# A change to a kernel

A Trainium2 kernel in raw Bass. Each change is traced through the code before it is run; then its result is given, and at the end why.

## The inputs

From the reference program:

~~~python
D_MODEL = 2048
BATCH = 1
SEQ = 256
DEPTH = 1
HEAD_DIM = 128
N_HEADS_DSA = 8
N_HEADS_MOBA = 8
KV_LATENT = 256
IDX_HEADS = 16
IDX_DIM = 64
DSA_TOPK_MAX = 256
MOBA_BLOCK = 256
MOBA_TOPK_MAX = 3
N_MEM = 256
N_HEADS_MEM = 4
D_FF = -(-8 * D_MODEL // (3 * 256)) * 256
ATTN_Q_BLOCK = 128
MOBA_Q_BLOCK = 64
DSA_WIDTH = N_HEADS_DSA * HEAD_DIM
MOBA_WIDTH = N_HEADS_MOBA * HEAD_DIM
MEM_WIDTH = N_HEADS_MEM * HEAD_DIM
SPLIT_SIZES = (DSA_WIDTH, KV_LATENT, IDX_HEADS * IDX_DIM, IDX_DIM, IDX_HEADS,
               MOBA_WIDTH, MOBA_WIDTH, MOBA_WIDTH, D_MODEL, D_MODEL)
IN_WIDTH = sum(SPLIT_SIZES)
ALPHA = (2.0 * DEPTH) ** 0.25
BETA = (8.0 * DEPTH) ** -0.25
LN_EPS = 1e-5
D_MIX = D_MODEL
D_FOURIER = D_MIX // 2
N_FOURIER_GROUPS = 4
FOURIER_GROUP = D_FOURIER // N_FOURIER_GROUPS
D_MLSTM = D_MIX - D_FOURIER
N_MLSTM_HEADS = 4
HEAD_V = D_MLSTM // N_MLSTM_HEADS
HEAD_QK = HEAD_V // 2
D_QK = N_MLSTM_HEADS * HEAD_QK
N_GATES = 4 * N_MLSTM_HEADS
CHUNK = 64
def setup_inputs(seed=0):
    out = dict(first_inputs(seed))
    for name, value in second_inputs(seed + 1).items():
        if name != "x":
            out[name + "_2"] = value
    return out
def setup_inputs(seed=0):
    import zlib
    import numpy as np
    out = dict(_drawn_inputs(seed))
    spreads = {}
    factors = {'b_gate': 8.0,
     'kv_norm_g': 8.0,
     'idx_k_norm_g': 8.0,
     'idx_k_norm_b': 8.0,
     'norm1_w_2': 8.0,
     'mlstm_norm_w_2': 28.144,
     'norm2_w_2': 8.0,
     'b_conv_2': 8.0,
     'norm_f_w_2': 7.681}
    for name, (base, spread) in spreads.items():
        noise = np.random.default_rng([zlib.crc32(name.encode()), seed]).standard_normal(out[name].shape)
        drawn = base * np.exp(spread * noise) if base else spread * noise
        out[name] = __import__('jax').numpy.asarray(drawn.astype(out[name].dtype))
    for name, factor in factors.items():
        out[name] = (out[name] * factor).astype(out[name].dtype)
    return out
~~~

## The kernel

This version passes the check below. Parts that the changes do not touch are left out, as marked.

~~~python
from contextlib import ExitStack
import numpy as np
import concourse.bass as bass
from concourse import mybir
F32 = mybir.dt.float32
F32R = mybir.dt.float32r
BF16 = mybir.dt.bfloat16
I32 = mybir.dt.int32
ALU = mybir.AluOpType
ACT = mybir.ActivationFunctionType
AX_X = mybir.AxisListType.X
P = 128
S = 256
T = S // P
D = 2048
KT = D // P
HD = 128
# ... lines 18 to 24 left out
FT = FF // P
# ... lines 26 to 38 left out
def skew(n, kt):
    return SKEW[n][min(kt, len(SKEW[n]) - 1)] // 4
def block_of(x, n, kt):
    first = S * kt + skew(n, kt)
    return x[:, first:first + S]
# ... lines 44 to 64 left out
SRC, _ = starts(WIDE)
COL, NCOL = starts(COLS)
SIZE = dict(WIDE)
# ... lines 68 to 73 left out
        self.eng, self.sem, self.n, self.i, self.per = eng, sem, 0, None, 0
    def mark(self, ins):
        ins.then_inc(self.sem, 1)
        self.n += 1
    def wait(self):
        self.eng.wait_ge(self.sem, at(self.n, self.i, self.per))
# ... lines 80 to 84 left out
def at(first, i=None, per=0):
    return first if i is None else i * per + first
def two_blocks(nc, x, xt, memt, stream, w_ada, cols, ln_cols, rows, ln_g, ln_b, norm_f, c_row, gate_bias, dft, out, max_store, gate_store):
    with ExitStack() as ctx:
        def sem(name):
            return ctx.enter_context(nc.semaphore(name))
        place = [16512]
        def sb(name, shape, dt=F32, offset=None):
            here = place[0] if offset is None else offset
            if offset is None:
# ... lines 95 to 102 left out
        xhi = sb("xhi", [P, KT * S + 128 // 4], F32R)
# ... lines 104 to 189 left out
        modulated = sb("modulated", [P, 2, 512], F32, at_pool + 16384)
# ... lines 191 to 218 left out
        ps = ctx.enter_context(nc.psum_tensor("ps", [P, 8, 512], F32))
# ... lines 220 to 253 left out
        hi_ready = sem("hi_ready")
        lo_ready = sem("lo_ready")
# ... lines 256 to 271 left out
        xT_done = sem("xT_done")
        xhi_ready = sem("xhi_ready")
        xlo_ready = sem("xlo_ready")
        shi_ready = sem("shi_ready")
        slo_ready = sem("slo_ready")
        var_ready = sem("var_ready")
        rstd_ready = sem("rstd_ready")
        mean_ready = sem("mean_ready")
        sq_ready = sem("sq_ready")
        ln_cols_landed = sem("ln_cols_landed")
        bank_done = sem("bank_done")
        ahead_hi = sem("ahead_hi")
        ahead_lo = sem("ahead_lo")
        added = sem("added")
        gated_ready = sem("gated_ready")
        shift_ready = sem("shift_ready")
        edge_sq = sem("edge_sq")
        edge_var = sem("edge_var")
        edge_root = sem("edge_root")
        normed = [sem(f"normed{t}") for t in range(T)]
        chunk_ready = [sem(f"chunk_ready{t}") for t in range(T)]
        scale_ready = sem("scale_ready")
        offset_ready = sem("offset_ready")
        weighted = sem("weighted")
        first_weighted = sem("first_weighted")
        mem_scaled = sem("mem_scaled")
        mem_rows_ready = sem("mem_rows_ready")
        res_ready = sem("res_ready")
# ... lines 300 to 306 stand in the diff
        ck_squared = sem("ck_squared")
        ck_ready = sem("ck_ready")
        kn_ready = sem("kn_ready")
        small_T = sem("small_T")
        ckhi_ready = sem("ckhi_ready")
        cklo_ready = sem("cklo_ready")
        ki_ready = sem("ki_ready")
        idx_done = sem("idx_done")
        idx_relu = sem("idx_relu")
        idx_added = sem("idx_added")
        qv_ready = sem("qv_ready")
        att_free = sem("att_free")
        att_scores = sem("att_scores")
        att_max = sem("att_max")
        att_exp = sem("att_exp")
        att_p = sem("att_p")
        att_T = sem("att_T")
        att_pT_ready = sem("att_pT_ready")
        att_o = sem("att_o")
        att_ohi = sem("att_ohi")
        sig_ready = sem("sig_ready")
        merged_ready = sem("merged_ready")
        m_scores = sem("m_scores")
        m_max = sem("m_max")
        m_exp = sem("m_exp")
        m_p = sem("m_p")
# ... lines 333 to 372 left out
        dve_order = sem("dve_order")
        def through(g, half=2):
# ... lines 375 to 383 left out
        def _(sp):
# ... lines 385 to 401 left out
            with sp.Fori(0, G // 4 - 1) as i:
                for s in range(4):
                    sp.wait_ge(lo_ready, at(2 * s + 2, i, 8))
                    sp.dma_start(raw[s][:], stream[at(s + 4, i, 4)]).then_inc(raw_landed[s], 16)
            for g in range(G // 4 * 4, G):
                sp.wait_ge(lo_ready, 2 * (g - 4) + 2)
# ... lines 408 to 503 left out
        def _(act):
# ... lines 505 to 508 left out
            def upper(g, i=None, per=0, halves=(0, 1), slot_of=None):
                if g >= G:
                    return
                for half in halves:
                    h = 2 * g + half
                    if g < 3 and half == 0 and i is None:
                        act.wait_ge(first_half_landed[g], 16)
                    elif g < 3 or half == 0:
                        act.wait_ge(raw_landed[g % 4], at(16 * (g // 4 + 1), i, 4 * per))
                    if slot_of is not None:
                        act.wait_ge(weights_used, 2 * slot_of + half + 1)
                    elif h >= 4:
                        act.wait_ge(weights_used, at(h - 3, i, 2 * per))
                    act.activation(whi[:, h % 4], raw[g % 4][:, 1024 * half:1024 * half + 1024], ACT.Copy)\
                       .then_inc(hi_ready, 1)
            def x_first_upper(b):
                if b in xT_landed:
                    act.wait_ge(xT_landed[b], 16)
                act.activation(blocks_of(xhi, 1, b), xT[:, 2 * b:2 * b + 2], ACT.Copy).then_inc(xhi_ready, 1)
            def x_upper(n, b0=0, b1=8, bank=0):
                for b in range(b0, b1):
                    act.wait_ge(xT_done, 8 * (n - 2) + b + 1)
                    act.activation(blocks_of(xhi, n, b), ps[:, bank + b].rearrange("p (k t) -> p k t", k=2), ACT.Copy)\
                       .then_inc(xhi_ready, 1)
            def x_upper_scaled(n, b, scale, shift):
                if b % 2 == 0:
                    act.wait_ge(xT_done, 8 * (n - 2) + b + 1)
                    if b >= 2:
                        act.wait_ge(xlo_ready, 8 * (n - 1) + b - 1)
                    for f in range(2):
                        k = 2 * b + f
                        order.mark(act.activation(modulated[:, 0, S * f:S * f + S], ps[:, 4 + b % 4, S * f:S * f + S], ACT.Identity,
                                                  bias=shift[:, k:k + 1], scale=scale[:, k:k + 1]))
                    order.wait()
                else:
                    act.wait_ge(odd_modulated, 4 * (n - 3) + b // 2 + 1)
                act.activation(blocks_of(xhi, n, b), modulated[:, b % 2].rearrange("p (k t) -> p k t", k=2), ACT.Copy)\
                   .then_inc(xhi_ready, 1)
            def edge_square(e, t, k):
                act.wait_ge(added, 8 * e + 4 * t + k + 1)
                if e < 2 and k == 0:
                    act.wait_ge(shift_ready, 2 * e + t + 1)
                act.activation(ps[:, 4 * t + k], res[:, t, cut(k)], ACT.Square, bias=shift_of(t) if e < 2 else 0.0,
                               accum_out=square_sums(t, k, 1)).then_inc(edge_sq, 1)
            def edge_squares(e, t, k0=0, k1=4):
                for k in range(k0, k1):
                    edge_square(e, t, k)
            def normed_squares(t):
                for k in range(4):
                    act.wait_ge(normed[t], k + 1)
                    act.activation(ps[:, 4 * t + k], res[:, t, cut(k)], ACT.Square, accum_out=square_sums(t, k, 1))\
                       .then_inc(edge_sq, 1)
            def centred_rows():
                act.wait_ge(offset_ready, 1)
                for k in range(4):
                    act.activation(res[:, 0, cut(k)], res[:, 0, cut(k)], ACT.Identity, bias=offset_of(0), scale=scale_of(0))\
                       .then_inc(chunk_ready[0], 1)
            def scaled_rows(count):
                act.wait_ge(scale_ready, count)
                for k in range(4):
                    act.activation(xn[:, 0, cut(k)], res[:, 0, cut(k)], ACT.Copy, scale=scale_of(0)).then_inc(chunk_ready[0], 1)
            def root(t, count):
                act.wait_ge(edge_var, count)
                act.activation(root_of(t), spread(t), ACT.Sqrt, scale=4.0).then_inc(edge_root, 1)
            def second_upper_of_next(g):
# ... lines 574 to 590 stand in the diff
            def upper_of_next(g):
                upper(g, halves=(0,), slot_of=g - 4)
            def second_squares(e, g):
                edge_squares(e, 1, 0, 2)
                upper_of_next(g)
                edge_squares(e, 1, 2, 3)
                second_upper_of_next(g)
                edge_squares(e, 1, 3, 4)
            def first_chunk(n, g, scale, shift):
                first_uppers(n, scale, shift)
                upper(g + 1)
                for b in range(2, 8):
                    x_upper_scaled(n, b, scale, shift)
                    upper(g + (b + 2) // 2, halves=(b % 2,))
            def read_out(c, g, dst, func=ACT.Copy, half=2, i=None, per=0):
                act.wait_ge(weights_used, at(through(g, half), i, 2 * per))
                if i is not None:
                    params_in_place()
                act.activation(dst, pair(c), func).then_inc(pair_read[c % 2], 1)
            def read_out_rows(c, g, dst, func=ACT.Copy, half=2):
                act.wait_ge(weights_used, through(g, half))
                act.activation(dst, ps[:, 2 * (c % 2):2 * (c % 2) + 2, :], func).then_inc(pair_read[c % 2], 1)
            def tiles4(tensor, k0):
                return tensor[:, k0:k0 + 4].rearrange("p k t -> p (k t)")
            g0 = AT["latent"]
            def first_tile_upper(k):
                return act.activation(whi[:, 0, FEW * k:FEW * k + FEW], raw[0][:, FEW * k:FEW * k + FEW], ACT.Copy)
# ... lines 618 to 622 left out
            first_tile_upper(2).then_inc(hi_ready, 1)
# ... lines 624 to 645 left out
            act.activation(ckhi[:].rearrange("p c t -> p (c t)"), ps[:, 4], ACT.Copy).then_inc(ckhi_ready, 1)
            act.wait_ge(small_T, 2)
            act.activation(kiT[:], ps[:, 5, 0:S], ACT.Copy).then_inc(ki_ready, 1)
# ... lines 649 to 656 left out
            for n in range(8):
                g = AT["v_moba"] + n
                upper(g + 1)
                for h in (2 * n, 2 * n + 1):
# ... lines 661 to 663 left out
                    act.activation(idx_r[:, h % 2], ps[:, 4 + h % 4], ACT.Relu, scale=IDX_DIM ** -0.5).then_inc(idx_relu, 1)
# ... lines 665 to 683 left out
            for head in range(HEADS):
                g, q = g0 + 2 * head, head % 4
                for j in range(2):
                    act.activation(qs[:, j], qk[:, 8 * j + head], ACT.Copy).then_inc(qv_ready, 1)
                    act.activation(vs[:, j], vall[:, :, 1024 * j + HD * head:1024 * j + HD * head + HD], ACT.Copy)\
                       .then_inc(qv_ready, 1)
                upper(g + 1)
                for j in range(2):
                    for t, (k0, k1) in enumerate(((0, 128), (128, 384))):
                        act.wait_ge(att_max, 4 * head + 2 * j + t + 1)
                        act.activation(att_e[:, j, k0:k1], att_s[:, j, k0:k1], ACT.Exp, bias=misc(8 + 2 * j + t),
                                       accum_out=misc(12 + 2 * j + t)).then_inc(att_exp, 1)
                upper(g + 2)
                for j in range(2):
                    act.wait_ge(att_T, 2 * head + j + 1)
                    act.activation(att_pT[:, j], ps[:, 6 + j, 0:384], ACT.Copy).then_inc(att_pT_ready, 1)
# ... lines 700 to 703 left out
            def gate(n, src, c, i):
# ... lines 705 to 707 left out
                for m in range(4):
                    ins = act.activation(sig[:, n, S * m:S * m + S], src(m), ACT.Sigmoid,
                                         bias=col[:, bass.ds(at(COL["b_gate"] + KT * n + u + m, i, 8), 1)])
# ... lines 711 to 720 left out
            def wide_start(name, n_ln=None, gamma=gamma, beta=beta):
                act.wait_ge(weights_used, through(AT[name] - 1))
                if n_ln is not None:
# ... lines 724 to 728 left out
            def first_turn(src, hi=shi):
                for s in range(4):
                    act.activation(hi[:, s], src[:, s], ACT.Copy).then_inc(shi_ready, 1)
            def later_turns(name, src, n0, turns, hi=shi):
                g0 = AT[name] + 4 * n0
                def turn(i):
                    for s in range(4):
                        act.activation(hi[:, s], src[:, at(4 * n0 + s, i, 4)], ACT.Copy).then_inc(shi_ready, 1)
# ... lines 737 to 742 left out
            def more_upper(name, s, halves=(0, 1)):
                g = AT[name] + SIZE[name] - 4 + s
                act.wait_ge(raw_landed[g % 4], 16 * (g // 4 + 1))
                for half in halves:
                    act.activation(more_hi[name][:, 2 * (s - 1) + half], raw[g % 4][:, 1024 * half:1024 * half + 1024], ACT.Copy)\
                       .then_inc(hi_ready, 1)
# ... lines 749 to 751 left out
            def last_turn(name, src, n0, hi=shi):
                last = AT[name] + SIZE[name] - 1
                def source(s):
                    act.activation(hi[:, s], src[:, 4 * n0 + s], ACT.Copy).then_inc(shi_ready, 1)
                def half_of_more(s, half):
                    g = last - 3 + s
                    act.wait_ge(raw_landed[g % 4], 16 * (g // 4 + 1))
                    return act.activation(more_hi[name][:, 2 * (s - 1) + half], raw[g % 4][:, 1024 * half:1024 * half + 1024], ACT.Copy)
                def half_of_last(half):
                    act.wait_ge(raw_landed[last % 4], 16 * (last // 4 + 1))
                    act.wait_ge(weights_used, 2 * (last - 4) + half + 1)
                    return act.activation(whi[:, (2 * last + half) % 4], raw[last % 4][:, 1024 * half:1024 * half + 1024], ACT.Copy)
# ... lines 764 to 773 left out
                half_of_more(1, 1).then_inc(hi_ready, 2)
                half_of_more(2, 1).then_inc(hi_ready, 2)
                half_of_last(1).then_inc(hi_ready, 2)
            def squares(src, counts, centred, rows=(0, 1), dst=None):
                for t in rows:
                    act.wait_ge(mean_ready if centred else res_ready, counts[t])
                    bias = misc(2 + t) if centred else 0.0
                    act.activation(ps[:, 4 * t:4 * t + 4].rearrange("p b n -> p (b n)") if dst is None else dst[:], src[:, t],
                                   ACT.Square, bias=bias, accum_out=misc(4 + t)).then_inc(sq_ready, 1)
# ... lines 783 to 790 left out
            def mem_upper(part):
                act.wait_ge(mem_landed, 16 * part + 16)
                for q in range(2):
                    k = 8 * part + 4 * q
                    act.activation(mhi[:, k:k + 4], mem_part[:, 4 * q:4 * q + 4], ACT.Copy).then_inc(mhi_ready, 1)
# ... lines 796 to 823 left out
            for h in range(HEADS_MEM):
                act.wait_ge(m_max, h + 1)
                for t in range(T):
                    act.activation(mem_p[:, h, S * t:S * t + S], ps[:, 4 + h, S * t:S * t + S], ACT.Exp, bias=misc(8 + 2 * h + t),
                                   scale=HD ** -0.5, accum_out=misc(24 + 2 * h + t)).then_inc(m_exp, 1)
# ... lines 829 to 831 left out
            for h in range(HEADS_MEM):
                act.wait_ge(m_T, h + 1)
                act.activation(mem_pT[:, h], ps[:, spare + h % 2], ACT.Copy).then_inc(m_pT, 1)
# ... lines 835 to 840 left out
            for h in range(HEADS_MEM):
                act.wait_ge(m_o, h + 1)
                act.activation(shi[:, h], ps[:, 4 + h, 0:S], ACT.Copy).then_inc(shi_ready, 1)
# ... lines 844 to 897 left out
            for g in range(g0, g0 + 4):
                upper(g + 1)
                if g == g0 + 1:
                    act.wait_ge(g_abs, 1)
                    act.activation(g_e[:], g_e[:], ACT.Exp, scale=-1.0).then_inc(g_exp, 1)
# ... lines 903 to 906 left out
            for n in range(8):
                upper(g0 + n + 1)
                if n % 4 == 3:
# ... lines 910 to 913 left out
                    for t in range(T):
                        ins = act.activation(lv[:, t, 2 * (n // 4):2 * (n // 4) + 2, 0:DV],
                                             ps[:, 2 * (c % 2) + t].rearrange("p (h v) -> p h v", h=2), ACT.Copy)
                    ins.then_inc(pair_read[c % 2], 1)
            act.wait_ge(g_stab, 1)
            act.activation(g_m[:], g_m[:], ACT.Exp, scale=-1.0).then_inc(g_floor, 1)
# ... lines 920 to 925 left out
            for n in range(4):
# ... lines 927 to 935 left out
                act.activation(le[:], lx[:], ACT.Exp, scale=-1.0).then_inc(l_e, 1)
                if n < 2:
                    read_out(c, g0 + 3, tiles4(so, 4 * n), ACT.Sigmoid)
                else:
# ... lines 940 to 942 left out
                    act.activation(uf_late[:], ps[:, 2 * (c % 2) + 1], ACT.Copy).then_inc(uf_copied, 1)
# ... lines 944 to 946 left out
            for h in range(4):
# ... lines 948 to 950 left out
                act.activation(fa_late[:, h % 2], ps[:, bank_of(h), S:2 * S], ACT.Copy).then_inc(f_copied, 1)
                if h == 2:
                    l_squared(LH - 1)
            for h in range(4):
                act.wait_ge(f_second, h + 1)
                act.activation(fy[:, h], ps[:, bank_of(h)], ACT.Copy).then_inc(f_read, 1)
                ends = ps[:, bank_of(h), 0:2 * P + 2].rearrange("p (f k) -> p f k", f=2)[:, :, P // 2:P + 1:P // 2]
                act.activation(mixT[:, 8 + 2 * h:10 + 2 * h, 0:P + 1:P], ends, ACT.Copy).then_inc(f_read, 1)
# ... lines 959 to 973 left out
            def middle_tap(q, i):
# ... lines 975 to 978 left out
                for m in range(4):
                    tap = at(COL["w_conv"] + 2 * FT + FT * q + m, i, 4)
                    bias = at(COL["b_conv"] + FT * q + m, i, 4)
                    ins = act.activation(conv[:, q, S * m:S * m + S], pair(c0 + q)[:, S * m:S * m + S], ACT.Identity,
                                         bias=col[:, bass.ds(bias, 1)], scale=col[:, bass.ds(tap, 1)])
# ... lines 984 to 1014 left out
            def first_row_out(k):
                act.wait_ge(first_weighted, k + 1)
                act.activation(xn[:, 0, cut(k)], xn[:, 0, cut(k)], ACT.Copy, scale=scale_of(0)).then_inc(act_out_ready, 1)
# ... lines 1018 to 1029 left out
            for k in range(2, 4):
                act.activation(xn[:, 1, cut(k)], xn[:, 1, cut(k)], ACT.Copy, scale=scale_of(1)).then_inc(act_out_ready, 1)
        @block.vector
        def _(dve):
            order = Order(dve, dve_order)
            def rest(g, i=None, per=0, halves=(0, 1)):
                if g >= G:
                    return
                for half in halves:
                    h = 2 * g + half
                    dve.wait_ge(hi_ready, at(h + 1, i, 2 * per))
                    dve.tensor_tensor(wlo[:, h % 4], raw[g % 4][:, 1024 * half:1024 * half + 1024], whi[:, h % 4].bitcast(F32),
                                      ALU.subtract).then_inc(lo_ready, 1)
            def x_first_rest(b):
                dve.wait_ge(xhi_ready, b + 1)
                dve.tensor_tensor(blocks_of(xlo, 1, b), xT[:, 2 * b:2 * b + 2], blocks_of(xhi, 1, b).bitcast(F32), ALU.subtract)\
                   .then_inc(xlo_ready, 1)
            def x_rest(n, b0, b1, bank):
                for b in range(b0, b1):
                    dve.wait_ge(xhi_ready, 8 * (n - 1) + b + 1)
                    dve.tensor_tensor(blocks_of(xlo, n, b), ps[:, bank + b].rearrange("p (k t) -> p k t", k=2),
                                      blocks_of(xhi, n, b).bitcast(F32), ALU.subtract)\
                       .then_inc(xlo_ready, 1)
            def x_odd_scaled(n, b, scale, shift):
                dve.wait_ge(xT_done, 8 * (n - 2) + b + 1)
                if b >= 2:
                    dve.wait_ge(xlo_ready, 8 * (n - 1) + b - 1)
                for f in range(2):
                    k = 2 * b + f
                    ins = dve.tensor_scalar(modulated[:, 1, S * f:S * f + S], ps[:, 4 + b % 4, S * f:S * f + S],
                                            scale[:, k:k + 1], shift[:, k:k + 1], ALU.mult, ALU.add)
                ins.then_inc(odd_modulated, 1)
            def x_rest_scaled(n, b):
                dve.wait_ge(xhi_ready, 8 * (n - 1) + b + 1)
# ... lines 1064 to 1078 stand in the diff
                rest(g, halves=(1,))
                x_rest_scaled(n, 1)
                rest(g + 1, halves=(0,))
                for b in range(2, 8):
                    if b % 2 == 1:
                        x_odd_scaled(n, b, scale, shift)
                    x_rest_scaled(n, b)
                    rest(g + (b + 1) // 2, halves=((b + 1) % 2,))
                rest(g + 4, halves=(1,))
            def modulation(n, i=None, per=0):
                slot = n % 2
                dve.wait_ge(ada_landed[slot], at(16 * (n // 2 + 1), i, 8 * per))
                dve.scalar_tensor_tensor(out=ada[slot][:], in0=ada[slot][:], scalar=1.0, in1=cb[:], op0=ALU.mult, op1=ALU.mult,
                                         accum_out=mod[:, bass.ds(at(n, i, per), 1)]).then_inc(ada_used, 1)
            g0, wide_n = AT["latent"], LATENT + IDX_DIM + IDX_HEADS
            def first_tile_rest(k):
                return dve.tensor_tensor(wlo[:, 0, FEW * k:FEW * k + FEW], raw[0][:, FEW * k:FEW * k + FEW],
                                         whi[:, 0, FEW * k:FEW * k + FEW].bitcast(F32), ALU.subtract)
            x_first_rest(0)
            dve.wait_ge(first_tile_hi, 1)
            first_tile_rest(0).then_inc(first_tile_lo, 1)
            dve.wait_ge(first_tile_hi, 2)
            first_tile_rest(1).then_inc(first_tile_lo, 1)
            x_first_rest(1)
            dve.wait_ge(hi_ready, 1)
            first_tile_rest(2).then_inc(lo_ready, 1)
            rest(g0, halves=(1,))
# ... lines 1106 to 1182 left out
            def best_rounds(n):
                for _ in range(n):
                    order.wait()
                    for t, (work, _, _) in enumerate(seen):
                        order.mark(dve.max(best8[:, t], work))
                    order.wait()
                    for t, (work, _, _) in enumerate(seen):
# ... lines 1190 to 1214 left out
            with dve.Fori(0, 2) as i:
                order.enter(i, 24)
                for q in range(4):
                    g = g0 + 2 * q
                    for j, mask in enumerate((chosen, causal)):
# ... lines 1220 to 1223 left out
                    for j in range(2):
# ... lines 1225 to 1229 left out
                        for t, (k0, k1) in enumerate(((0, 128), (128, 384))):
                            dve.tensor_reduce(misc(8 + 2 * j + t), att_s[:, j, k0:k1], AX_X, ALU.max, negate=True)\
                               .then_inc(att_max, 1)
                    for j in range(2):
# ... lines 1234 to 1236 left out
                        for t, (k0, k1) in enumerate(((0, 128), (128, 384))):
                            dve.tensor_scalar(att_e[:, j, k0:k1], att_e[:, j, k0:k1], misc(12 + 2 * j + t), None, ALU.mult)\
# ... lines 1239 to 1248 left out
            def first_turn(name, src, hi=shi, lo=slo):
                for s in range(4):
                    dve.wait_ge(shi_ready, SRC[name] + s + 1)
                    dve.tensor_tensor(lo[:, s], src[:, s], hi[:, s].bitcast(F32), ALU.subtract).then_inc(slo_ready, 1)
            def rests_of_first_turn(name, ada0=None):
                for s in range(4):
                    rest(AT[name] + s + 1)
                    if ada0 is not None and s in (1, 2):
                        modulation(ada0 + s - 1)
            def later_turns(name, src, n0, turns, ada0=None, hi=shi, lo=slo):
                g0, k0 = AT[name] + 4 * n0, SRC[name] + 4 * n0
                def turn(i):
                    for s in range(4):
                        dve.wait_ge(shi_ready, at(k0 + s + 1, i, 4))
                        dve.tensor_tensor(lo[:, s], src[:, at(4 * n0 + s, i, 4)], hi[:, s].bitcast(F32), ALU.subtract)\
                           .then_inc(slo_ready, 1)
                        rest(g0 + s + 1, i, 4)
                        if ada0 is not None and s in (1, 2):
# ... lines 1267 to 1272 left out
            def more_rest(name, s, halves=(0, 1)):
                g = AT[name] + SIZE[name] - 4 + s
                for half in halves:
                    b = 2 * (s - 1) + half
                    dve.wait_ge(hi_ready, 2 * g + half + 1)
                    dve.tensor_tensor(more_lo[:, b], raw[g % 4][:, 1024 * half:1024 * half + 1024], more_hi[name][:, b].bitcast(F32),
                                      ALU.subtract).then_inc(lo_ready, 1)
            def last_turn(name, src, n0, hi=shi, lo=slo):
                last = AT[name] + SIZE[name] - 1
                turns_before = 3 * ("down1", "out2", "down2").index(name)
                def source(s):
                    dve.wait_ge(shi_ready, SRC[name] + 4 * n0 + s + 1)
                    dve.tensor_tensor(lo[:, s], src[:, 4 * n0 + s], hi[:, s].bitcast(F32), ALU.subtract).then_inc(slo_ready, 1)
# ... lines 1286 to 1303 left out
                dve.wait_ge(hi_ready, through(last - 2))
                half_of_more(1, 1).then_inc(lo_ready, 2)
                dve.wait_ge(hi_ready, through(last - 1))
                half_of_more(2, 1).then_inc(lo_ready, 2)
                dve.wait_ge(hi_ready, through(last))
                half_of_last(1).then_inc(lo_ready, 2)
# ... lines 1310 to 1577 left out
            for d in range(2):
                for n, dst in enumerate((g_in, g_fo)):
                    q = 32 * (2 * d + n)
                    ins = dve.tensor_scalar(dst[:, d], ps[q:q + LH, 2 * (c % 2), 0:S], gbias[q:q + LH, :], None, ALU.add)
# ... lines 1582 to 1736 left out
            def side_taps(q, side, i):
# ... lines 1738 to 1741 left out
                bank = pair(c0 + q)
                to, fro = (1, 0) if side == 0 else (0, 1)
                for m in range(4):
                    tap = at(COL["w_conv"] + 4 * FT * side + FT * q + m, i, 4)
                    ins = dve.scalar_tensor_tensor(
                        out=conv[:, q, S * m + to:S * m + to + S - 1], in0=bank[:, S * m + fro:S * m + fro + S - 1],
# ... lines 1748 to 1798 left out
            for k in range(2):
                dve.tensor_scalar(xn[:, 1, cut(k)], xn[:, 1, cut(k)], scale_of(1), None, ALU.mult).then_inc(out_ready, 1)
            first_row_out(3)
        @block.tensor
        def _(pe):
            def keep_busy(count, bank=0):
                for _ in range(count):
                    pe.matmul(ps[:, bank], warm[:], warm[:, 0:1].to_broadcast([P, 512]), start=True, stop=True, skip_group_check=True)
            def transposed_block(n, src, b):
                for t in range(T):
                    pe.wait_ge(chunk_ready[t], 4 * (n - 3) + b // 2 + 1)
                if b >= 4:
                    pe.wait_ge(xlo_ready, 8 * (n - 1) + b - 3)
                for f in range(2):
                    k = 2 * b + f
                    bank, first = (4 + b % 4, S * f) if b >= 2 else (4 + b + 2 * f, 0)
                    for t in range(T):
                        ins = pe.transpose(ps[:, bank, first + P * t:first + P * t + P], src[:, t, P * k:P * k + P], ident[:])
                    if (b, f) == (0, 0):
                        ins.then_inc(first_T, 1)
                ins.then_inc(xT_done, 1)
            def first_chunk(n, name, src, squared, waiting):
                def blocks_beside(half):
                    if half + 2 < 8:
                        transposed_block(n, src, half + 2)
                pe.wait_ge(edge_sq, squared)
# ... lines 1825 to 1831 stand in the diff
            def blocks_in(hi, lo):
                return (lambda kt: hi[:, kt]), (lambda kt: lo[:, kt])
            def bank_pair(c, i=None, per=0):
                if c >= 2:
# ... lines 1836 to 1847 stand in the diff
                for k in range(ks):
                    kt = k0 + k
                    if h == 0:
                        pe.wait_ge(xlo_ready, k // 2 + 1)
                        if k < 2:
# ... lines 1853 to 1861 stand in the diff
                                o = ps[:, 2 * (c % 2) + m // 2, S * (m % 2):S * (m % 2) + S]
                                ins = pe.matmul(o, w[:, k, P * m:P * m + P], a(kt), start=begins and n == 0 and m % 2 == 0,
                                                stop=ends and n == 2, skip_group_check=True)
                            else:
                                o = ps[:, 2 * (c % 2) + m, 0:width]
                                ins = pe.matmul(o, a(kt)[:, P * m:P * m + P], w[:, k, :], start=begins and n == 0,
                                                stop=ends and n == 2, skip_group_check=True)
                ins.then_inc(weights_used, 1)
            def chunk(g0, c, form, left, tiles=4, k0=0, i=None, per=0, chunks=0, fresh=None, beside=None):
                bank_pair(c, i, chunks)
                for s in range(tiles):
                    for half in range(2):
                        product(g0 + s, half, c, form, left, k0 + 4 * s + 2 * half, 2, 512, s == 0 and half == 0,
                                s == tiles - 1 and half == 1, i, per, fresh)
                        if beside is not None:
                            beside(2 * s + half)
            def wide_tile(g, k, s, i=None, left=(shi, slo), first=False, reads_of=(), rows_first=False):
                hi, lo = left
                steps = [(half, t) for half in range(2) for t in range(T)]
                if s == 3:
                    steps.sort(key=lambda step: step[1])
                if first:
                    steps = [(half, t) for half in range(2) for t in reversed(range(T))]
                if rows_first:
                    steps.sort(key=lambda step: step[1])
                pe.wait_ge(slo_ready, at(k + 1, i, 4))
                for n_step, (half, t) in enumerate(steps):
                    h = 2 * g + half
                    if t == 0 or first:
                        pe.wait_ge(lo_ready, at(h + 1, i, 8))
# ... lines 1892 to 1897 left out
                    for a, w in ((hi, whi), (hi, wlo), (lo, whi)):
                        for n in range(2):
                            ins = pe.matmul(ps[:, 4 * t + 2 * half + n], a[:, s, P * t:P * t + P],
                                            w[:, h % 4, 512 * n:512 * n + 512], start=first and a is hi and w is whi, stop=False,
                                            skip_group_check=True)
                    if n_step == 3 or (s < 3 and not rows_first and n_step == 1):
                        ins.then_inc(weights_used, 1)
                    elif (s == 3 or rows_first) and n_step == 2:
                        ins.then_inc(weights_used, 1)
                    elif s == 3 and n_step == 1:
                        ins.then_inc(first_rows_done, 1)
            def first_two(g, k, left, reads_of):
                hi, lo = left
                steps = [(1, 0, 0), (1, 1, 0), (1, 0, 1), (0, 1, 0), (0, 0, 0), (1, 1, 1), (0, 0, 1), (0, 1, 1)]
                for n_step, (t, half, s) in enumerate(steps):
                    h = 2 * (g + s) + half
                    pe.wait_ge(slo_ready, k + s + 1)
                    pe.wait_ge(lo_ready, h + 1)
# ... lines 1916 to 1919 left out
                    for m, (a, w) in enumerate(((hi, whi), (hi, wlo), (lo, whi))):
                        for n in range(2):
                            ins = pe.matmul(ps[:, 4 * t + 2 * half + n], a[:, s, P * t:P * t + P],
                                            w[:, h % 4, 512 * n:512 * n + 512], start=s == 0 and m == 0, stop=False,
                                            skip_group_check=True)
# ... lines 1925 to 1928 left out
            def last_four(name, g, k, left):
                hi, lo = left
                begins = SIZE[name] == 4
                def sources_and_weights(s, half):
# ... lines 1933 to 1936 left out
                    return (hi, upper), (hi, lower), (lo, upper)
                def step(t, s, n, a, w, m):
                    return pe.matmul(ps[:, 4 * t + n], a[:, s, P * t:P * t + P], w[:, 512 * (n % 2):512 * (n % 2) + 512],
                                     start=begins and s == 0 and m == 0, stop=s == 3 and m == 2, skip_group_check=True)
                def first_rows_by_tiles():
                    for s in range(4):
                        pe.wait_ge(slo_ready, k + s + 1)
                        for half in range(2):
                            pe.wait_ge(lo_ready, 2 * (g + s) + half + 1)
                            passes = sources_and_weights(s, half)
                            if s < 3:
                                for m, (a, w) in enumerate(passes):
                                    for n in (2 * half, 2 * half + 1):
                                        step(0, s, n, a, w, m)
                            else:
                                for n in (2 * half, 2 * half + 1):
                                    for m, (a, w) in enumerate(passes):
                                        ins = step(0, s, n, a, w, m)
                                    ins.then_inc(bank_done, 1)
                def first_rows_by_halves():
                    turns_before = 3 * ("down1", "out2", "down2").index(name)
                    for s in range(4):
                        pe.wait_ge(slo_ready, k + s + 1)
                        if s == 0:
                            pe.wait_ge(lo_ready, 2 * g + 1)
# ... lines 1962 to 1964 left out
                        if s < 3:
                            for m, (a, w) in enumerate(passes):
                                for n in range(2):
                                    step(0, s, n, a, w, m)
                        else:
                            for n in range(2):
                                for m, (a, w) in enumerate(passes):
                                    ins = step(0, s, n, a, w, m)
                                ins.then_inc(bank_done, 1)
                    for n in (2, 3):
                        for s in range(4):
                            if n == 2:
                                pe.wait_ge(lo_ready, through(g + s))
                            for m, (a, w) in enumerate(sources_and_weights(s, 1)):
# ... lines 1979 to 1984 left out
                for n in range(4):
                    for s in range(4):
                        for m, (a, w) in enumerate(sources_and_weights(s, n // 2)):
# ... lines 1988 to 1992 left out
                        elif s == 3:
                            ins.then_inc(bank_done, 1)
            def wide(name, turns, left=(shi, slo), reads_of=(), rows_first=False):
                g0, k0 = AT[name], SRC[name]
                if turns > 1:
                    if name == "down2":
                        first_two(g0, k0, left, reads_of)
                    for s in range(2 if name == "down2" else 0, 4):
                        wide_tile(g0 + s, k0 + s, s, None, left, s == 0, reads_of, s == 0 and rows_first)
                    with pe.Fori(0, turns - 1 if name == "out1" else turns - 2) as i:
                        for s in range(4):
                            wide_tile(g0 + 4 + s, k0 + 4 + s, s, i, left)
                if name != "out1":
                    last_four(name, g0 + 4 * turns - 4, k0 + 4 * turns - 4, left)
            pe.wait_ge(warm_built, 1)
            keep_busy(20, 7)
            g, c = AT["latent"], CH["latent"]
            for n in range(6):
                product(g + n // 2, n % 2, c, "N", tokens(1), 3 * n, min(3, KT - 3 * n), LATENT + IDX_DIM + IDX_HEADS, n == 0,
                        n == 5, fresh=1)
# ... lines 2013 to 2032 left out
            for s in range(8):
# ... lines 2034 to 2038 left out
                for t in range(T):
                    for h in (2 * s, 2 * s + 1):
                        r0 = IDX_DIM * (h % 2)
                        ins = pe.matmul(ps[:, 4 + h % 4, S * t:S * t + S], qi[r0:r0 + IDX_DIM, s, P * t:P * t + P],
                                        kiT[r0:r0 + IDX_DIM, :], start=True, stop=True, skip_group_check=True)
# ... lines 2044 to 2057 left out
            with pe.Fori(0, 2) as i:
                for q in range(4):
# ... lines 2060 to 2062 left out
                    for n in range(4):
                        product(g0 + 2 * q + n // 2, n % 2, c, "T", tokens(1), 8 * (q % 2) + 2 * n, 2, 512, q % 2 == 0 and n == 0,
                                q % 2 == 1 and n == 3, i, 8)
                        if n == 0:
                            pe.wait_ge(qv_ready, at(4 * q + 4, i, 16))
                            pe.wait_ge(att_free, at(2 * q + 1, i, 8))
                            for j, k0 in enumerate((24, 16)):
                                key = qk[:, at(k0 + q, i, 4)]
                                pe.matmul(ps[:, 4 + j, 0:128], qs[:, j, 0:128], key[:, 0:128], start=True, stop=True,
                                          skip_group_check=True)
                                pe.matmul(ps[:, 4 + j, 128:384], qs[:, j, 128:256], key, start=True, stop=True,
                                          skip_group_check=True).then_inc(att_scores, 1)
# ... lines 2075 to 2081 left out
                        if n == 3:
                            for j in range(2):
                                pe.wait_ge(att_pT_ready, at(2 * q + j + 1, i, 8))
                                pe.matmul(ps[:, 4 + j, 0:S], vs[:, j, 0], att_pT[:, j, 0:256], start=True, stop=False,
                                          skip_group_check=True)
                                pe.matmul(ps[:, 4 + j, P:S], vs[:, j, 1], att_pT[:, j, 256:384], start=False, stop=True,
                                          skip_group_check=True).then_inc(att_o, 1)
# ... lines 2089 to 2100 left out
            def queries_beside(half):
                if half in (6, 7):
                    pe.wait_ge(res_ready, 3)
                    for b in range(4 * half - 24, 4 * half - 20):
                        if b >= 4:
                            pe.wait_ge(xlo_ready, 8 + b - 3)
# ... lines 2107 to 2111 left out
                        ins.then_inc(xT_done, 1)
            def scores_beside(half):
                if half == 0:
                    pe.wait_ge(pair_read[CH["q_mem"] % 2], reads(CH["q_mem"]))
                    for h in range(HEADS_MEM):
                        for t in range(T):
                            ins = pe.matmul(ps[:, 4 + h, S * t:S * t + S], qmT[:, h, P * t:P * t + P], kmT[:, h], start=True,
                                            stop=True, skip_group_check=True)
# ... lines 2120 to 2133 left out
            chunk(AT["q_mem"], CH["q_mem"], "T", tokens(2), fresh=2)
# ... lines 2135 to 2137 left out
            for h in range(HEADS_MEM):
                pe.wait_ge(m_pT, h + 1)
                for k in range(2):
                    ins = pe.matmul(ps[:, 4 + h, 0:S], vm[:, k, HD * h:HD * h + HD], mem_pT[:, h, S * k:S * k + S],
                                    start=k == 0, stop=k == 1, skip_group_check=True)
# ... lines 2143 to 2158 left out
            def gate_columns():
                pe.wait_ge(g_floor, 1)
                for n, src in enumerate((g_a, g_m)):
# ... lines 2162 to 2165 left out
                for n, first in enumerate((2 * KT, 5 * KT)):
                    ins = pe.transpose(ps[0:KT, 6, P + P * n:P + P * n + P], mod[:, first:first + KT], ident[:])
                ins.then_inc(g_cols_T, 1)
            def l_products(h):
# ... lines 2170 to 2173 left out
                for st in range(T):
                    ins = pe.matmul(ps[:, 5, S * st:S * st + S], lk[:, h, P * st:P * st + P], lq[:, h], start=True, stop=True,
                                    skip_group_check=True)
                ins.then_inc(l_st, 1)
            def l_values(h):
                pe.wait_ge(l_p, h + 1)
                for d in range(2):
                    for t in range(T):
                        mine = [b for b in BLOCKS if b[0] == d and b[2] <= P * t < b[3]]
                        for n, (_, st, t0, _, c0) in enumerate(mine):
                            q = c0 + P * t - t0
                            ins = pe.matmul(ps[:, 4 + 2 * d + t, 0:DV + 1], lp[:, q:q + P], lv[:, st, h, 0:DV + 1], start=n == 0,
                                            stop=n == len(mine) - 1, skip_group_check=True)
# ... lines 2187 to 2205 left out
            def f_tokens(h):
                c = CH["fourier"] + h // 2
                pe.wait_ge(pair_read[c % 2], reads(c))
                for f in range(2):
                    o = ps[:, bank_of(h), S * f:S * f + S]
                    for part in range(2):
                        left = uf[:, part, S * h + P * f:S * h + P * f + P]
                        if part == 0:
                            ins = pe.matmul(o[:, 64:192], left, dftc[:, 512:640], start=f == 0, stop=f == 1, skip_group_check=True)
                        else:
                            for outer in range(2):
                                ins = pe.matmul(o[:, 192 * outer:192 * outer + 64], left, dftc[:, 640 + 64 * outer:704 + 64 * outer],
                                                start=False, stop=f == 1, skip_group_check=True)
                ins.then_inc(f_first, 1)
            def f_width(h):
                pe.wait_ge(f_halved, h + 1)
                for part, k0, width in ((0, 0, P + 1), (1, P + 1, P - 1)):
                    for fo in range(2):
                        o = 2 * (P + 1) * part + width * fo
                        ins = pe.matmul(ps[:, bank_of(h), o:o + width], dftc[:, 2 * P * part + P * fo:2 * P * part + P * fo + P],
                                        fa[h][:, fo, k0:k0 + width], start=part + fo == 0, stop=part + fo == 2,
                                        skip_group_check=True)
# ... lines 2228 to 2337 left out
~~~

## The check

Each version is built for the chip and then run in the instruction-level simulator with its race detector on. The run must end, and the outputs must be finite and agree with the reference within bounds. A version can fail by a data race, a semaphore race, a deadlock, NaN or inf, wrong values, a read of memory that it has not written, or a refusal by the build. The simulator fills memory that was never written with NaN and refuses most reads of bytes that still belong to an earlier tile.

## Change 1, to the kernel above

~~~diff
--- before.py
+++ after.py
@@ -300,7 +300,6 @@
         mod_ready = sem("mod_ready")
         odd_modulated = sem("odd_modulated")
         first_T = sem("first_T")
-        first_odd = sem("first_odd")
         first_hi = sem("first_hi")
         first_lo = sem("first_lo")
         first_rows_done = sem("first_rows_done")
@@ -574,17 +573,16 @@
                 act.wait_ge(weights_used, 2 * (g - 4) + 5)
                 act.activation(whi[:, (2 * g + 1) % 4], raw[g % 4][:, 1024:2048], ACT.Copy).then_inc(hi_ready, 1)
             def first_uppers(n, scale, shift):
-                def even_scaled(b, bank):
-                    order.mark(act.activation(modulated[:, b, 0:S], ps[:, bank, 0:S], ACT.Identity, bias=shift[:, 2 * b:2 * b + 1],
-                                              scale=scale[:, 2 * b:2 * b + 1]))
-                    order.wait()
+                def scaled(dst, k, bank):
+                    return act.activation(dst, ps[:, bank, 0:S], ACT.Identity, bias=shift[:, k:k + 1], scale=scale[:, k:k + 1])
                 act.wait_ge(first_T, n - 2)
-                even_scaled(0, 4)
-                act.activation(block_of(xhi, n, 0), modulated[:, 0, 0:S], ACT.Copy).then_inc(first_hi, 1)
-                act.wait_ge(first_odd, n - 2)
-                act.activation(block_of(xhi, n, 1), modulated[:, 0, S:2 * S], ACT.Copy).then_inc(xhi_ready, 1)
+                scaled(block_of(xhi, n, 0), 0, 4).then_inc(first_hi, 1)
+                act.wait_ge(xT_done, 8 * (n - 2) + 1)
+                scaled(block_of(xhi, n, 1), 1, 6).then_inc(xhi_ready, 1)
                 act.wait_ge(xT_done, 8 * (n - 2) + 2)
-                even_scaled(1, 5)
+                order.mark(scaled(modulated[:, 1, 0:S], 2, 5))
+                scaled(modulated[:, 1, S:2 * S], 3, 7).then_inc(odd_modulated, 1)
+                order.wait()
                 act.wait_ge(odd_modulated, 4 * (n - 3) + 1)
                 act.activation(blocks_of(xhi, n, 1), modulated[:, 1].rearrange("p (k t) -> p k t", k=2), ACT.Copy)\
                    .then_inc(xhi_ready, 1)
@@ -1064,15 +1062,17 @@
                 dve.tensor_tensor(blocks_of(xlo, n, b), modulated[:, b % 2].rearrange("p (k t) -> p k t", k=2),
                                   blocks_of(xhi, n, b).bitcast(F32), ALU.subtract).then_inc(xlo_ready, 1)
             def first_chunk(n, g, scale, shift):
-                def odd_scaled(b, bank):
-                    dve.wait_ge(xT_done, 8 * (n - 2) + b + 1)
-                    return dve.tensor_scalar(modulated[:, b, S:2 * S], ps[:, bank, 0:S], scale[:, 2 * b + 1:2 * b + 2],
-                                             shift[:, 2 * b + 1:2 * b + 2], ALU.mult, ALU.add)
-                odd_scaled(0, 6).then_inc(first_odd, 1)
+                def scaled(k, bank):
+                    order.mark(dve.tensor_scalar(modulated[:, 0, S * k:S * k + S], ps[:, bank, 0:S], scale[:, k:k + 1],
+                                                 shift[:, k:k + 1], ALU.mult, ALU.add))
+                    order.wait()
+                dve.wait_ge(first_T, n - 2)
+                scaled(0, 4)
                 dve.wait_ge(first_hi, n - 2)
                 dve.tensor_tensor(block_of(xlo, n, 0), modulated[:, 0, 0:S], block_of(xhi, n, 0).bitcast(F32), ALU.subtract)\
                    .then_inc(first_lo, 1)
-                odd_scaled(1, 7).then_inc(odd_modulated, 1)
+                dve.wait_ge(xT_done, 8 * (n - 2) + 1)
+                scaled(1, 6)
                 dve.wait_ge(xhi_ready, 8 * (n - 1) + 1)
                 dve.tensor_tensor(block_of(xlo, n, 1), modulated[:, 0, S:2 * S], block_of(xhi, n, 1).bitcast(F32), ALU.subtract)\
                    .then_inc(xlo_ready, 1)
@@ -1825,7 +1825,7 @@
                 keep_busy(waiting)
                 transposed_block(n, src, 0)
                 transposed_block(n, src, 1)
-                keep_busy(2)
+                keep_busy(1)
                 chunk(AT[name], CH[name], "T", tokens(n), fresh=n, beside=blocks_beside)
             def tokens(n):
                 return (lambda kt: block_of(xhi, n, kt)), (lambda kt: block_of(xlo, n, kt))
@@ -1836,12 +1836,10 @@
                     pe.wait_ge(pair_read[c % 2], at(c // 2, i, per))
             def product(g, half, c, form, left, k0, ks, width, first, last, i=None, per=0, fresh=None):
                 h = 2 * g + half
-                by_single = fresh is not None and fresh >= 3 and k0 == 0
-                if by_single:
-                    pe.wait_ge(first_lo, fresh - 2)
-                elif fresh is not None and h > 0:
+                by_pass = fresh is not None and fresh >= 3 and k0 <= 2
+                if fresh is not None and h > 0 and not by_pass:
                     pe.wait_ge(xlo_ready, 8 * (fresh - 1) + (k0 + ks + 1) // 2)
-                if h > 0:
+                if h > 0 and not by_pass:
                     pe.wait_ge(lo_ready, at(h + 1, i, 2 * per))
                 hi, lo = (w[:, h % 4, 0:ks * width].rearrange("p (k n) -> p k n", k=ks) for w in (whi, wlo))
                 lhi, llo = left
@@ -1853,9 +1851,27 @@
                             pe.wait_ge(first_tile_lo, k + 1)
                         else:
                             pe.wait_ge(lo_ready, 1)
-                    if by_single and k == 1:
-                        pe.wait_ge(xlo_ready, 8 * (fresh - 1) + 1)
                     begins, ends = first and k == 0, last and k == ks - 1
+                    if by_pass:
+                        for n, (w, a) in enumerate(((hi, lhi), (lo, lhi), (hi, llo))):
+                            if n == 0:
+                                pe.wait_ge(hi_ready, h + 1)
+                                if kt == 0:
+                                    pe.wait_ge(first_hi, fresh - 2)
+                                else:
+                                    pe.wait_ge(xhi_ready, 8 * (fresh - 1) + kt // 2 + 1)
+                            if n == 1:
+                                pe.wait_ge(lo_ready, h + 1)
+                            if n == 2:
+                                if kt == 0:
+                                    pe.wait_ge(first_lo, fresh - 2)
+                                else:
+                                    pe.wait_ge(xlo_ready, 8 * (fresh - 1) + kt // 2 + 1)
+                            for m in range(4):
+                                o = ps[:, 2 * (c % 2) + m // 2, S * (m % 2):S * (m % 2) + S]
+                                ins = pe.matmul(o, w[:, k, P * m:P * m + P], a(kt), start=begins and n == 0 and m % 2 == 0,
+                                                stop=ends and n == 2, skip_group_check=True)
+                        continue
                     for m in range(width // P if form == "T" else T):
                         for n, (w, a) in enumerate(((hi, lhi), (hi, llo), (lo, lhi))):
                             if form == "T":
~~~

### Trace

1. Hunks in order.
- Semaphore `first_odd` is removed.
- ACT `first_uppers`: blocks 0 and 1 of `xhi` are written straight from banks 4 and 6. `modulated[:, 1]` is filled by ACT from banks 5 and 7, and ACT increments `odd_modulated`.
- DVE `first_chunk`: DVE fills `modulated[:, 0]` from banks 4 and 6, with `order` waits. It waits on `first_T` and then `xT_done`.
- PE first chunk: `keep_busy(2)` becomes `keep_busy(1)`.
- PE `product`: `by_pass` replaces `by_single` for `k0 <= 2`, with a wait before each pass. The passes run hi·hi, lo·hi, hi·lo.

2. Removed name. Every printed use of `first_odd` goes: the declaration, the ACT wait and the DVE increment. The ACT wait guarded a read of `modulated[:, 0, S:2*S]`, and ACT no longer makes that read.

3. Count of `odd_modulated` for n = 3. ACT gives 1 in `first_uppers`, and DVE `x_odd_scaled` gives 1 each for b = 3, 5, 7, so the total is 4. ACT waits for 4(n-3)+1 = 1, then b//2+1 = 2, 3, 4. For n = 4 the base is 4 and the wait is for 5, which fits.
Could a DVE increment meet ACT's wait for 1? DVE reaches b = 3 only after `x_rest_scaled(n, 1)`, which waits for `xhi_ready` at 8(n-1)+2. ACT gives that after the wait for 1. For n = 4, ACT has already waited for 4 at b = 7 of n = 3. The two incrementers are ordered.

4. ACT read-after-write on `modulated[:, 1]`. The first half carries `order.mark`, followed by `order.wait()`. The second half increments `odd_modulated`, and ACT waits on it before the Copy. Both halves are covered. The DVE reader `x_rest_scaled(n, 1)` waits for the `xhi_ready` that follows the Copy.

5. DVE read-after-write on `modulated[:, 0]`. `scaled(0, 4)` marks and waits, and then the subtract also waits for `first_hi` n-2. `scaled(1, 6)` marks and waits, and then `xhi_ready` 8(n-1)+1 is awaited. The next overwrite is ACT's b = 2, which waits for `xlo_ready` 8(n-1)+1, given by the second subtract. The first subtract comes earlier on the same FIFO engine. The next round's DVE write at n = 4 follows `x_rest_scaled(3, 6)` on DVE, itself after ACT's use of that half. How `Order` leaves a `Fori` is left out.

6. Values. ACT rounds a fused scale-and-add into `xhi`, while DVE computes its own fp32 product and sum. `xlo` is the DVE value minus `xhi`, so hi + lo equals DVE's value whatever the small difference in rounding. Operands are legal: ACT and DVE each read one PSUM tensor and [P, 1] scalars, and write SBUF.

7. PE waits for n = 3, first half (k0 = 0, ks = 2). kt = 0 waits `hi_ready` h+1 and `first_hi` 1, then `lo_ready` h+1, then `first_lo` 1. kt = 1 waits `xhi_ready` 17 and `xlo_ready` 17. The second half (k0 = 2) has kt = 2, 3 waiting `xhi_ready` 18 and `xlo_ready` 18. The producers match: ACT gives 17 for block 1 and 18 for blocks 2 and 3, and DVE likewise. k0 = 4 and later take the old path, with (4+2+1)//2 = 3, so 19.

8. Accumulation. For k = 0, n = 0 the start flag is set at m = 0 and m = 2, the first matmul of each of the two banks. m = 1 and m = 3 find cleared bits and overwrite. The later passes add. `ins` is set before `continue`, and `weights_used` is still incremented after the loop.

9. Does anything circle? DVE's first block needs `first_T` and `first_hi`, which need only PE's transposes and ACT. PE's first product needs `first_lo`, then `xlo_ready` 17. `lo_ready` for half 1 comes from `rest(g, halves=(1,))`, whose printed place needs `hi_ready` only. No cycle is visible.

10. Reuse of banks 4 to 7 by PE. Block 2 goes to bank 6 after product 0, whose kt = 1 waited `xhi_ready` 17 and `xlo_ready` 17, so both engines' reads of bank 6 are finished. Block 3 to bank 7 follows the wait for 18, after ACT's read of that bank. Block 4 to bank 4 waits `xlo_ready` 17, and block 5 to bank 5 waits 18. PE writes are ordered after all reads.

11. Are the two readers of bank 4 ordered with each other? ACT: `act.wait_ge(first_T, n - 2)`, then `scaled(block_of(xhi, n, 0), 0, 4)` reads `ps[:, 4, 0:S]`. DVE: `dve.wait_ge(first_T, n - 2)`, then `scaled(0, 4)` reads the same `ps[:, 4, 0:S]`. One PE increment releases both, and DVE's wait for `first_hi` stands only after its read. Nothing orders the pair.
The Trainium skill's PSUM page says that ScalarE and VectorE reading one bank × quadrant at once raise `PSUM_COLLISION`, reads against reads included, and that the readers get wrong data. All 128 partitions are touched, so all four quadrants meet.

12. Bank 6 repeats it. ACT waits `xT_done` 8(n-2)+1 and reads `ps[:, 6, 0:S]`, and DVE waits the same value and reads the same bytes. DVE's preceding `first_hi` wait orders it after ACT's bank 4 read, not after ACT's bank 6 read.
The old code kept them apart: ACT read banks 4 and 5, DVE 6 and 7. For b >= 2 each whole block's bank is still read by one engine. Banks 5 and 7 are now ACT's alone and are clean.

13. Weighing. Semaphore counts, accumulation, bank reuse and SBUF order all close. What stays open is the unordered pair of reads of bank 4, and then of bank 6, by ScalarE and VectorE, released by the same increment. Whether the race detector counts two reads as a bank conflict is the remaining doubt. If it does not, the version would pass. The forecast is a PSUM bank conflict on bank 4 in the first chunk with n = 3.

Verdict before the run: it fails with a data race (chance of passing: 36 in 100).

### Result

The version failed with a data race.

~~~text
PsumBankConflict: PSUM bank conflict (core 0): Activation READ(ps) and the earlier DVE READ(ps) both use PSUM bank 4, partitions 0-31, and nothing orders them: the earlier instruction is DVE instruction #620 and engine Activation is only synchronized with DVE instructions through #616.
Prior Instruction I-4344 : DVE TensorScalarPtr wait:S[first_T]>=1 out=[dt.float32@modulated_133_set:[[1024, 128], [1, 256]]] in=[dt.float32@ps_set+2048:[[4096, 128], [1, 256]], dt.float32@ln_col_118_set:[[32, 128], [1, 1]], dt.float32@ln_col_118_set+16:[[32, 128], [1, 1]]] op0=AluOpType.mult reverse0=False op1=AluOpType.add reverse1=False apply_transpose=False is_tensor_scalar_addr=False is_scalar_tensor_tensor=False is_tensor_tensor_scan=False negate_second_output=False  update:S[dve_order]++1
Current Instruction I-1681 : ACT Activation wait:S[first_T]>=1 out=[dt.float32r@xhi_55_set+28:[[4128, 128], [1, 256]]] in=[dt.float32@ps_set+2048:[[4096, 128], [1, 256]], dt.float32@ln_col_118_set+16:[[32, 128], [1, 1]], dt.float32@ln_col_118_set:[[32, 128], [1, 1]], 0] func=ActivationFunctionType.Identity  update:S[first_hi]++1
~~~

## Trying a fix

Step 11 found this: DVE I-4344 and Activation I-1681 read bank 4 behind the same `first_T` >= 1. Step 12's bank 6 is the same slip. A repair can order each pair; moving DVE's later waits ahead of its reads does so and leaves ACT's earlier `xhi` writes undelayed.

~~~diff
--- before.py
+++ after.py
@@ -1068,11 +1068,11 @@
                     order.wait()
                 dve.wait_ge(first_T, n - 2)
+                dve.wait_ge(first_hi, n - 2)
                 scaled(0, 4)
-                dve.wait_ge(first_hi, n - 2)
                 dve.tensor_tensor(block_of(xlo, n, 0), modulated[:, 0, 0:S], block_of(xhi, n, 0).bitcast(F32), ALU.subtract)\
                    .then_inc(first_lo, 1)
                 dve.wait_ge(xT_done, 8 * (n - 2) + 1)
+                dve.wait_ge(xhi_ready, 8 * (n - 1) + 1)
                 scaled(1, 6)
-                dve.wait_ge(xhi_ready, 8 * (n - 1) + 1)
                 dve.tensor_tensor(block_of(xlo, n, 1), modulated[:, 0, S:2 * S], block_of(xhi, n, 1).bitcast(F32), ALU.subtract)\
                    .then_inc(xlo_ready, 1)
~~~

ACT increments `first_hi` when its bank 4 read completes and `xhi_ready` to 8(n-1)+1 when its bank 6 read does, so each DVE read now follows ACT's. No count changes. ACT needs nothing from DVE before those increments, so no cycle appears. PE still refills the banks behind `xlo_ready`. The remaining risk is a second fault hidden by the first, perhaps in left-out users of the memory under `modulated` or in the new PE waits. Chance of passing: 87 in 100.

The patched version passed the check.

The run confirms that both reordered waits pass together; neither was tested alone, and the patched version was not run on a chip. The patch cures the fault: DVE reads banks 4 and 6 after ACT has read them. It gives up the overlap of each of DVE's two scalings with ACT's scaling of the same block. `first_T` and `xT_done` on DVE are now implied by ACT's increments, so they add no order.

## Why change 1 failed

The deciding rule is that two engines may not read one PSUM bank in one quadrant at once, and that waits on the same TensorE increment do not order those engines. The first part stands on the Trainium skill's PSUM page, and the message applies it. The second part shows in the message: both instructions carry `wait:S[first_T]>=1`, and yet "nothing orders them". On a chip, reads that overlap in time raise the collision error and mostly return wrong data; this version was not run on a chip.

Before the change, the division of banks between the engines protected these lines, with no wait needed between the readers.

The trace in hindsight. The forecast was right, and step 11 decided it. Step 13's doubt, "Whether the race detector counts two reads as a bank conflict", is settled: the message says READ against READ.

Step 9 is false in "whose printed place needs `hi_ready` only". In DVE's queue, `rest(g, halves=(1,))` stands behind the waits for `first_T`, `first_hi`, `xT_done` 8(n-2)+1 and `xhi_ready` 8(n-1)+1. No cycle follows, since PE and ACT supply those without `lo_ready` of that half.

Step 12's finding that the bank 6 reads are also unordered is sound but unnamed by the message; the patched version orders it by `xhi_ready`.

To carry over. When a change makes two different engines among TensorE, ScalarE and VectorE access the same PSUM bank in the same quadrant, two reads included, check that one engine's access waits, directly or through a chain of waits, for the other's to complete; a shared wait on the TensorE producer does not order two readers.
